# A change to a kernel

A Trainium2 kernel in Tile. Each change is traced through the code before it is run; then its result is given, and at the end why.

## The inputs

From the reference program:

~~~python
D_MODEL = 1024
BATCH = 1
SEQ = 256
DEPTH = 2
N_MIXERS = 2
HEAD_DIM = 64
NSA_HEADS = D_MODEL // HEAD_DIM
NSA_KV_GROUPS = 4
NSA_HEADS_PER_GROUP = NSA_HEADS // NSA_KV_GROUPS
CMP_BLOCK = 32
CMP_STRIDE = 16
CMP_HIDDEN = 256
SLC_BLOCK = 64
SLC_TOPK = 16
WINDOW = 512
Q_BLOCK = 128
N_BRANCHES = 3
NSA_Q_WIDTH = NSA_HEADS * HEAD_DIM
NSA_KV_WIDTH = NSA_KV_GROUPS * HEAD_DIM
NSA_PROJ = NSA_Q_WIDTH + 2 * N_BRANCHES * NSA_KV_WIDTH + N_BRANCHES * NSA_HEADS
ROPE_THETA = 500000.0
ROPE_DIM = HEAD_DIM // 4
RWKV_HEAD_SIZE = 64
RWKV_HEADS = D_MODEL // RWKV_HEAD_SIZE
DECAY_LORA = 64
AAA_LORA = 64
MV_LORA = 32
GATE_LORA = 160
D_FF = 4 * D_MODEL
N_NSA = (DEPTH + N_MIXERS - 1) // N_MIXERS
N_RWKV = DEPTH // N_MIXERS
N_VRES = max(N_RWKV - 1, 0)
NORM_EPS = 1e-5
GN_EPS = 64e-5
NEG_INF = -1e30
SEL_FORCE = 1e30
kernel_name = "nsa_rwkv7_hybrid_trunk"
~~~

The reference program's inputs, by name, type and shape:

~~~text
x: float32 [1, 256, 1024]
norm_mix: float32 [2, 1024]
norm_mlp: float32 [2, 1024]
norm_final: float32 [1024]
mlp_w1: float32 [2, 1024, 4096]
mlp_w2: float32 [2, 4096, 1024]
nsa_w_in: float32 [1, 1024, 2608]
nsa_cmp_pe_k: float32 [1, 32, 64]
nsa_cmp_w1_k: float32 [1, 2048, 256]
nsa_cmp_w2_k: float32 [1, 256, 64]
nsa_cmp_pe_v: float32 [1, 32, 64]
nsa_cmp_w1_v: float32 [1, 2048, 256]
nsa_cmp_w2_v: float32 [1, 256, 64]
nsa_w_out: float32 [1, 1024, 1024]
rwkv_x_mix: float32 [1, 6, 1024]
rwkv_w_rkv: float32 [1, 3, 1024, 1024]
rwkv_w0: float32 [1, 1024]
rwkv_w1: float32 [1, 1024, 64]
rwkv_w2: float32 [1, 64, 1024]
rwkv_a0: float32 [1, 1024]
rwkv_a1: float32 [1, 1024, 64]
rwkv_a2: float32 [1, 64, 1024]
rwkv_g1: float32 [1, 1024, 160]
rwkv_g2: float32 [1, 160, 1024]
rwkv_k_k: float32 [1, 1024]
rwkv_k_a: float32 [1, 1024]
rwkv_r_k: float32 [1, 1024]
rwkv_ln_w: float32 [1, 1024]
rwkv_ln_b: float32 [1, 1024]
rwkv_w_out: float32 [1, 1024, 1024]
rwkv_v0: float32 [0, 1024]
rwkv_v1: float32 [0, 1024, 32]
rwkv_v2: float32 [0, 32, 1024]
~~~

## The kernel

This version passes the check below. Parts that the changes do not touch are left out, as marked.

~~~python
from contextlib import ExitStack
import numpy as np
import concourse.bass as bass
import concourse.tile as tile
from concourse import mybir
from concourse._compat import with_exitstack
F32 = mybir.dt.float32
F32R = mybir.dt.float32r
AF = mybir.ActivationFunctionType
ALU = mybir.AluOpType
AX = mybir.AxisListType
PSUM = bass.MemoryType.PSUM
D = 1024
S = 256
NT = S // 128
KT = D // 128
DFF = 4 * D
H = 16
DH = 64
G = 4
NCMP = 15
EPS = 1e-5
GN_EPS = 64e-5
SCALE = DH ** -0.5
NEG = -1e30
KAPPA = -0.5 * float(np.exp(-0.5))
C = 64
NCH = S // C
(V_GN0, V_GM0, V_GN1, V_GM1, V_MR, V_MW, V_MK, V_MV, V_MA, V_MG,
 V_A0, V_KK, V_KA, V_RK) = range(14)
NV = 14
NSA_ORDER = ("K a0 h0 h1 l2 q0 q1 q2 q3 h2 G l3 T0 s0 a1 h3 s1 w0 H q4 q5 q6 q7 w1 "
             "C0 T1 s2 C1 s3 s4 P0 v0 v1 w2 P1 v2 s5 w3 s6 w4 v3 w5 v4 v5 w6 s7 v6 w7 v7").split()
LAG = 2
TAIL = 4
NF = DFF // 128
NPERM, NMID, NSLOT = 12, 18, 29
def _mlp_order():
    o, done = [], 0
    for f in range(NF):
        o.append((0, f))
        if f >= LAG and done < NF - TAIL:
            o.append((1, done))
            done += 1
    return o + [(1, f) for f in range(done, NF)]
# ... lines 46 to 83 left out
CONST, COFF = _consts()
def _chunk_b(w, k0, c0):
    return w[k0 * 128:(k0 + 2) * 128, c0:c0 + 512].reshape(2, 128, 512).transpose(1, 0, 2).reshape(128, 1024)
def _chunk_a(w, c0):
    return w[:, c0:c0 + 128].reshape(8, 128, 128).transpose(1, 0, 2).reshape(128, 1024)
def _head_order():
    return [(2 * gp + s) * 4 + hg for gp in range(2) for hg in range(4) for s in range(2)]
def _prepare(i):
    i = {k: np.asarray(v) for k, v in i.items()}
# ... lines 93 to 105 left out
    def mlp(l):
        w2s = i["mlp_w2"][l].reshape(NF, 128, D)
        for j, f in _mlp_order():
            ch.append(w2s[f] if j else _chunk_a(i["mlp_w1"][l], f * 128))
    mlp(0)
    rkv = i["rwkv_w_rkv"][0]
# ... lines 112 to 117 left out
    def ktile(w):
        return f(w.reshape(-1, 128, w.shape[1]).transpose(1, 0, 2).reshape(128, -1))
# ... lines 120 to 139 left out
_INS = ["wb", "x", "wg", "cw1k", "cw1v", "cw2", "vecs", "l1", "w2", "a2", "g2", "rows", "cst"]
@with_exitstack
def trunk(ctx: ExitStack, tc: tile.TileContext, wb, x_in, wg, cw1k, cw1v, cw2, vecs_in, l1, w2, a2, g2, rows,
          cst_in, out, stage=99, dbg=None):
    nc = tc.nc
    mm = nc.tensor.matmul
    act = nc.scalar.activation
    V = nc.vector
    P = nc.gpsimd
    cons = ctx.enter_context(tc.tile_pool(name="cons", bufs=1))
    wpool = ctx.enter_context(tc.tile_pool(name="wpool", bufs=1))
    ps = ctx.enter_context(tc.tile_pool(name="ps", bufs=4, space=PSUM))
    x = cons.tile([128, NT, D], F32, name="x")
    cst = cons.tile([128, CONST.shape[1]], F32, name="cst")
    vec = cons.tile([128, vecs_in.shape[1]], F32, name="vec")
    def load_x(t):
        for cb in range(2):
            nc.sync.dma_start(x[:, t, cb * 512:(cb + 1) * 512], x_in[:, t, cb * 512:(cb + 1) * 512])
# ... lines 158 to 160 left out
    def cc(name, **kw):
        o, n = COFF[name]
        a = cst[:, o:o + n]
        if kw:
            pat = kw.pop("pat")
            a = a.rearrange(pat, **kw)
        return a
    def vcol(v, k):
        return vec[:, v * KT + k:v * KT + k + 1]
    ident = cc("ident")
    neg_half = cons.tile([128, NT], F32, name="neg_half")
    P.memset(neg_half, -0.5)
    act(cons.tile([128, NT], F32, name="warm"), neg_half, AF.Copy)
    def pmm(shape, name):
        return ps.tile(shape, F32, tag="mm", name=name)
    def pacc(name, shape=(128, 512)):
        return ps.tile(list(shape), F32, tag="acc", name=name)
    wnext = [0]
    def wchunk(pattern=None, alloc=None, **dims):
        n = wnext[0]
        wnext[0] += 1
        st = wpool.tile([128, 1024], F32, tag="wst", bufs=4, name=f"wst{n}")
        nc.sync.dma_start(st, wb[n])
        alloc = alloc or (lambda tag: wpool.tile([128, 1024], F32R, tag=tag, bufs=5, name=f"{tag}{n}"))
        wh = alloc("wh")
        act(wh, st, AF.Copy)
        wl = alloc("wl")
        V.tensor_tensor(wl, st, wh.bitcast(F32), op=ALU.subtract)
        if pattern is None:
            return wh, wl
# ... lines 191 to 195 left out
    def big(shape, name, dt=F32, lim=NSLOT, hi=False):
        i = next((j for j in free if hi and j >= NMID), None) or next(j for j in free if j < lim)
        free.remove(i)
        t_ = (cons if i < NPERM else slot_pool[i < NMID]).tile(shape, dt, tag=f"s{i}", name=name)
        held[id(t_)] = (i, t_)
        return t_
    def done(*tiles):
        for t_ in tiles:
            if isinstance(t_, list):
                done(*t_)
            else:
                free.append(held.pop(id(t_))[0])
    def halves(name, dt=F32, n=S, lim=NSLOT, hi=False):
        return [big([128, 4, n], f"{name}{i}", dt, lim, hi) for i in range(2)]
    def kt(h, k, n=1):
        return h[k // 4][:, k % 4] if n == 1 else h[k // 4][:, k % 4:k % 4 + n]
    def mm3(o, lh, ll, rh, rl, first, last):
        mm(o, lh, rh, start=first, stop=False)
        mm(o, lh, rl, start=False, stop=False)
        return mm(o, ll, rh, start=False, stop=last)
    def mean_sq(name, pool, scr=None):
        ms = pool.tile([128, NT], F32, name=f"ms_{name}")
        if scr is None:
            scr = pool.tile([128, D], F32, tag="scr", bufs=1, name=f"scr_{name}")
        for t in range(NT):
            act(scr, x[:, t], AF.Square, accum_out=ms[:, t:t + 1])
        V.tensor_scalar(ms, ms, 1.0 / D, EPS, op0=ALU.mult, op1=ALU.add)
        return ms
    def rsqrt(ms, name, pool):
        r = pool.tile([128, ms.shape[1]], F32, name=f"rs_{name}")
        P.tensor_tensor(r, ms, neg_half[:, :ms.shape[1]], op=ALU.pow)
        return r
    last_split = [None, None]
    def after_split():
        es = ExitStack()
        for i_ in last_split:
            es.enter_context(tc.issue_after(i_.ins))
        return es
    def transposed_split(src, gv, h, l, t, name, cbs=(0, 1)):
        sl = slice(t * 128, (t + 1) * 128)
        for k in (4 * cb for cb in cbs):
            p = pmm([128, 4, 128], f"{name}p")
            for j in range(4):
                nc.tensor.transpose(p[:, j], src[:, t, (k + j) * 128:(k + j + 1) * 128], ident)
            for j in range(4):
                hh = kt(h, k + j)[:, sl]
                last_split[0] = act(hh, p[:, j], AF.Copy, scale=vcol(gv, k + j))
                last_split[1] = V.scalar_tensor_tensor(kt(l, k + j)[:, sl], p[:, j], vcol(gv, k + j), hh.bitcast(F32),
                                                       op0=ALU.mult, op1=ALU.subtract)
    def gemm_b(hT, lT, evac, ncols, ahead=None):
        for _ in gemm_parts(hT, lT, evac, ncols, ahead):
            pass
    def gemm_parts(hT, lT, evac, ncols, ahead=None):
        for cb in range(ncols // 512):
            acc = [pacc(f"acc{t}") for t in range(NT)]
            for kh in range(4):
                wh, wl = ahead.pop(0) if ahead else wchunk("p (k c) -> p k c", k=2)
                for t in range(NT):
                    for k in range(2):
# ... lines 255 to 262 left out
    def out_proj(hT, lT, name, after, tail=TAIL, hold=(), own=2):
# ... lines 264 to 266 left out
        def slot(tag):
            extra.append(big([128, 1024], f"{name}{tag}", F32R))
            return extra[-1]
        def part(kh, cb, t):
            if (kh, cb) not in wch:
                with ExitStack() as he:
                    for x_ in hold[min(len(wch), len(hold) - 1)] if hold else ():
                        he.enter_context(tc.issue_after(x_))
                    wch[kh, cb] = wchunk("p (k c) -> p k c", slot if len(wch) >= 8 - own else None, k=2)
            if (t, cb) not in acc:
                acc[t, cb] = pacc(f"{name}a{t}{cb}")
# ... lines 278 to 290 left out
        for t in range(NT):
            rest = sorted(od[-tail:], key=lambda o: (o[0] > 1 and o[1] + 1, o)) if t else od[-tail:]
            for i, (kh, cb) in enumerate(rest):
                part(kh, cb, t)
# ... lines 295 to 300 left out
    def mlp_input(gv, name):
        h, l = halves(f"{name}h", F32R, lim=NMID), halves(f"{name}l", F32R, lim=NMID)
        return (h, l), lambda t, cb: transposed_split(x, gv, h, l, t, name, (cb,))
    def mlp(hl, name, after, early=lambda: None):
        h, l = hl
        with tc.tile_pool(name=f"mlp{name}", bufs=1) as mp:
            r2 = mp.tile([128, NT], F32, name=f"r2{name}")
            acc = [[pacc(f"mo{t}{cb}") for cb in range(2)] for t in range(NT)]
            qq, w2 = {}, {}
            def second(f, t, cbs=(0, 1)):
                qh, ql = qq[f]
                if f not in w2:
                  with after_split() if f < 2 else ExitStack():
                    w2[f] = wchunk(alloc=(lambda tag: mp.tile([128, 1024], F32R, name=f"t{tag}{f}")) if f >= NF - TAIL else None)
                w2h, w2l = w2[f]
                sl = slice(t * 128, (t + 1) * 128)
                for cb in cbs:
                    cs = slice(cb * 512, (cb + 1) * 512)
                    m_ = mm3(acc[t][cb], qh[:, sl], ql[:, sl], w2h[:, cs], w2l[:, cs], f == 0, f == NF - 1)
                return m_
            for j, f in _mlp_order():
# ... lines 322 to 324 left out
                elif not j:
                    with after_split() if f in (2, 3) else ExitStack():
                        w1h, w1l = wchunk("p (k c) -> p k c", k=8)
                    pu = pmm([128, S], "mu")
                    for k in range(KT):
                        mm3(pu, w1h[:, k], w1l[:, k], kt(h, k), kt(l, k), k == 0, k == KT - 1)
                    r = mp.tile([128, S], F32, name="mr", bufs=3)
                    act(r, pu, AF.Relu)
                    q = mp.tile([128, S], F32, name="mq", bufs=3)
                    act(q, r, AF.Square)
                    qh = mp.tile([128, S], F32R, name="mqh", bufs=TAIL + 2)
                    act(qh, q, AF.Copy)
                    ql = mp.tile([128, S], F32R, name="mql", bufs=TAIL + 2)
# ... lines 338 to 348 left out
            for t in range(NT):
                for cbs in ((0,), (1,)) if t else ((0, 1),):
                    with tc.issue_after(m_.ins) if t else ExitStack():
                        for f in range(NF - TAIL, NF):
                            m_ = second(f, t, cbs)
# ... lines 354 to 357 left out
    def nsa():
        with ExitStack() as es:
            pool = es.enter_context(tc.tile_pool(name="nsa", bufs=1))
            kc = [big([128, 2 * G, 2, DH], f"kc{t}") for t in range(NT)]
            ks = pool.tile([128, NT, 512], F32, name="ks")
            kw = pool.tile([128, NT, 512], F32, name="kw")
            q = pool.tile([128, NT, D], F32, name="q")
            gate = pool.tile([128, NT, 3, H], F32, name="gate")
            cosd = cc("cosd", pat="p (t d) -> p t d", t=NT)
            sind = cc("sind", pat="p (t d) -> p t d", t=NT)
            def rope(a, t, n):
                v = a[:, :n * DH].rearrange("p (h d) -> p h d", d=DH)
                u1 = pool.tile([128, n, 16], F32, tag="rope1", bufs=2, name="rope1")
                u2 = pool.tile([128, n, 16], F32, tag="rope2", bufs=2, name="rope2")
                c_ = cosd[:, t][:, None, :].to_broadcast([128, n, 16])
                V.tensor_tensor(u1, v[:, :, :16], c_, op=ALU.mult)
                V.tensor_tensor(u2[:, :, :8], v[:, :, 8:16], sind[:, t, :8][:, None, :].to_broadcast([128, n, 8]), op=ALU.mult)
                V.tensor_tensor(u2[:, :, 8:], v[:, :, :8], sind[:, t, 8:][:, None, :].to_broadcast([128, n, 8]), op=ALU.mult)
                V.tensor_tensor(v[:, :, :16], u1, u2, op=ALU.add)
# ... lines 377 to 385 left out
            def evac(cb, t, p):
                if cb == 0:
                    act(kc[t], p.rearrange("p (h d) -> p h d", d=DH)[:, :, None, :].to_broadcast([128, 2 * G, 2, DH]),
                        AF.Copy, scale=rstd[:, t:t + 1])
                    rope(kc[t].rearrange("p h a d -> p (h a d)"), t, 2 * G)
                    return
                dst = (None, ks[:, t], kw[:, t], q[:, t, :512], q[:, t, 512:])[cb]
                act(dst, p, AF.Copy, scale=rstd[:, t:t + 1])
                if cb < 3:
                    rope(dst, t, G)
                else:
                    rope(dst, t, 8)
            hT, lT = (lambda k, sl: kt(h, k)[:, sl]), (lambda k, sl: kt(l, k)[:, sl])
            gemm_b(hT, lT, evac, 1024, ahead)
            ahead += [wchunk("p (k c) -> p k c", k=2) for _ in range(4)]
            wgt = pool.tile([128, KT, 48], F32, name="wgt")
            nc.sync.dma_start(wgt, wg.rearrange("p (k c) -> p k c", k=KT))
            wgh = pool.tile([128, KT, 48], F32R, name="wgh")
            act(wgh, wgt, AF.Copy)
            wgl = pool.tile([128, KT, 48], F32R, name="wgl")
            V.tensor_tensor(wgl, wgt, wgh.bitcast(F32), op=ALU.subtract)
            def gates():
                pg = pmm([128, S], "pg")
                for k in range(KT):
                    mm3(pg[:48], wgh[:, k], wgl[:, k], kt(h, k), kt(l, k), k == 0, k == KT - 1)
                gT = pool.tile([128, S], F32, name="gT")
                act(gT[:48], pg[:48], AF.Copy)
                pg = pmm([128, NT, 48], "pgT")
                for t in range(NT):
                    nc.tensor.transpose(pg[:, t], gT[:48, t * 128:(t + 1) * 128], ident[:48, :48])
                hr = pool.tile([128, NT], F32, name="hr")
                V.tensor_scalar(hr, rstd, 0.5, None, op0=ALU.mult)
                for t in range(NT):
                    act(gate[:, t].rearrange("p b h -> p (b h)"), pg[:, t], AF.Tanh, scale=hr[:, t:t + 1])
                V.tensor_scalar(gate, gate, 0.5, 0.5, op0=ALU.mult, op1=ALU.add)
            kcb = pool.tile([128, 2, 32], F32, name="kcb")
            vcr = pool.tile([128, 2, 2, DH], F32, name="vcr")
            P.memset(kcb, 0.0)
            cp = pool
            w2t = cp.tile([128, 2, 2, DH], F32, name="w2t")
            nc.sync.dma_start(w2t, cw2.rearrange("p (a k d) -> p a k d", a=2, k=2))
            w1t, flat = [[], []], []
            def load_w1(i):
                for a, w1d in enumerate((cw1k, cw1v)):
                    w1t[a].append(cp.tile([128, 4, 256], F32, tag="w1t", bufs=4, name=f"w1t{a}{i}"))
                    nc.sync.dma_start(w1t[a][i], w1d[:, i * 1024:(i + 1) * 1024].rearrange("p (m c) -> p m c", m=4))
            load_w1(0)
            load_w1(1)
            for a in range(2):
                src = big([128, G, S], f"src{a}")
                for g in range(0, G, 2):
                    p = pmm([128, 2, S], "srcp")
                    for j in range(2):
                        for t in range(NT):
                            nc.tensor.transpose(p[:, j, t * 128:(t + 1) * 128],
                                                kc[t][:, a * G + g + j].rearrange("p a d -> p (a d)"), ident)
                    act(src[:64, g:g + 2, :], p[:64], AF.Copy)
                    V.tensor_copy(src[64:, g:g + 2, :S - 1], p[64:, :, 1:])
                fl = big([128, 16, G, 16], f"flat{a}")
                P.memset(fl[:, :, :, NCMP:], 0.0)
                flat.append(fl)
                for g in range(G):
                    sv = src[:, g, :]
                    s_ap = bass.AP(tensor=sv.tensor, offset=sv.offset, ap=[sv.ap[0], [2, 16], [16, NCMP]])
                    pe_ = vec[:, NV * KT + 16 * a:NV * KT + 16 * a + 16]
                    V.tensor_tensor(fl[:, :, g, :NCMP], s_ap, pe_[:, :, None].to_broadcast([128, 16, NCMP]), op=ALU.add)
                done(src)
            done(kc)
            gemm_b(hT, lT, lambda cb, t, p: evac(cb + 2, t, p), 512, ahead)
            ph = []
            def hidden(ms_):
                if not ph:
                    ph.append(pmm([128, 256], "ph"))
                for m in ms_:
                    for a in range(2):
                        mm(ph[0][a * 64:a * 64 + 64], flat[a][:, m].rearrange("p g n -> p (g n)"), w1t[a][m // 4][:, m % 4],
                           start=m == 0, stop=m == 15)
            u = cp.tile([128, 256], F32, name="gu")
            y = cp.tile([128, 256], F32, name="gy")
            def gelu():
                act(u, ph[0], AF.Copy)
                V.tensor_tensor(y, u, u, op=ALU.mult)
                V.tensor_scalar(y, y, 0.044715, 1.0, op0=ALU.mult, op1=ALU.add)
                V.tensor_tensor(y, y, u, op=ALU.mult)
                act(y, y, AF.Tanh, scale=float(np.sqrt(2.0 / np.pi)))
                V.tensor_scalar(y, y, 0.5, 0.5, op0=ALU.mult, op1=ALU.add)
                V.tensor_tensor(y, y, u, op=ALU.mult)
            hids = cp.tile([128, 2, 2, G, 16], F32, name="hids")
            ind2 = cc("ind2")
            def blocks():
                pht = pmm([128, 2, 128], "pht")
                for j in range(2):
                    nc.tensor.transpose(pht[:, j], y[:, j * 128:(j + 1) * 128], ident)
                V.tensor_copy(hids.rearrange("p j a g n -> p j (a g n)"), pht)
                hid = [hids[:, :, a] for a in range(2)]
                pk = pmm([128, G, 16], "pk")
                for s in range(2):
                    for j in range(2):
                        mm(pk[s * 64:(s + 1) * 64].rearrange("p g n -> p (g n)"), w2t[:, 0, j], hid[0][:, j].rearrange("p g n -> p (g n)"), start=j == 0, stop=j == 1)
                for s in range(2):
                    V.tensor_copy(kcb[s * 64:(s + 1) * 64, :, s * 16:(s + 1) * 16],
                                  pk[s * 64:(s + 1) * 64].rearrange("p (a b) n -> p a b n", b=2)[:, :, s, :])
                for gp in range(2):
                    hr_ = cp.tile([128, 2, 4, 32], F32, name="hrep", bufs=2)
                    V.tensor_copy(hr_, hid[1][:, :, 2 * gp:2 * gp + 2, :].rearrange("p j a n -> p j (a n)")[:, :, None, :]
                                  .to_broadcast([128, 2, 4, 32]))
                    pv = pmm([128, DH], "pv")
                    for j in range(2):
                        mm(pv, hr_[:, j].rearrange("p h n -> p (h n)"), w2t[:, 1, j], start=j == 0, stop=j == 1)
                    for s in range(2):
                        V.tensor_scalar(vcr[:, gp, s], pv, ind2[:, s:s + 1], None, op0=ALU.mult)
            att = es.enter_context(tc.tile_pool(name="att", bufs=1))
            qT, kT = [], []
            def keys():
                for gp in range(2):
                    kT.append(big([128, 2, 2, S], f"kT{gp}"))
                    for s in range(2):
                        P.memset(kT[gp][(1 - s) * 64:(2 - s) * 64, s], 0.0)
                    p = pmm([128, 2, S], "kTp")
                    for b, kk in enumerate((ks, kw)):
                        for t in range(NT):
                            nc.tensor.transpose(p[:, b, t * 128:(t + 1) * 128], kk[:, t, gp * 128:(gp + 1) * 128], ident)
                    for s in range(2):
                        V.tensor_copy(kT[gp][s * 64:(s + 1) * 64, s], p[s * 64:(s + 1) * 64])
            def queries(i):
                qT.append(big([128, 4, S], f"qT{i}"))
                for k in range(4 * i, 4 * i + 4, 2):
                    p = pmm([128, 2, S], "qTp")
                    for j in range(2):
                        for t in range(NT):
                            nc.tensor.transpose(p[:, j, t * 128:(t + 1) * 128], q[:, t, (k + j) * 128:(k + j + 1) * 128], ident)
                    act(qT[i][:, k % 4:k % 4 + 2], p, AF.Copy)
            cm = cc("cmask")
            oh, ol = [], []
            def scores(pr):
                gp, hg = divmod(pr, 4)
                st = att.tile([128, 3, 2, 2, 2], F32, name="st", bufs=3)
                es_ = []
                S0s = pmm([128, 2, 2, 128], "S0")
                for s in range(2):
                    S0 = S0s[:, s]
                    mm(S0, qT[gp][:, hg, 0:128], kT[gp][:, s, :, :128], start=True, stop=True)
                    S1 = pmm([128, 2, S], "S1")
                    mm(S1, qT[gp][:, hg, 128:256], kT[gp][:, s], start=True, stop=True)
                    e0 = att.tile([128, 2, 128], F32, name="e0", bufs=5)
                    e1 = att.tile([128, 2, S], F32, name="e1", bufs=5)
                    for t, e, p, m in ((0, e0, S0, cm[:, 128:]), (1, e1, S1, cm)):
                        for b in range(2):
                            V.tensor_tensor_reduce(out=e[:, b], in0=p[:, b], in1=m, op0=ALU.add, op1=ALU.min, scale=-SCALE,
                                                   scalar=3.0e38, accum_out=st[:, 0, s, t, b:b + 1])
                    for t, e in ((0, e0), (1, e1)):
                        for b in range(2):
                            act(e[:, b], e[:, b], AF.Exp, scale=-1.0, bias=st[:, 0, s, t, b:b + 1],
                                accum_out=st[:, 1, s, t, b:b + 1])
                    es_.append((e0, e1))
                V.reciprocal(st[:, 2], st[:, 1])
                for s in range(2):
                    V.tensor_tensor(st[:, 2, s], st[:, 2, s], gate[:, :, 1:3, 2 * pr + s], op=ALU.mult)
                return st, es_
            def weigh(pr, st, es_):
                pt0 = []
                p1 = pacc("p1").rearrange("p (s b q) -> p s b q", s=2, b=2)
                for s in range(2):
                    e0, e1 = es_[s]
                    for t, e in ((0, e0), (1, e1)):
                        for b in range(2):
                            V.tensor_scalar(e[:, b], e[:, b], st[:, 2, s, t, b:b + 1], None, op0=ALU.mult)
                    p0 = pacc("p0").rearrange("p (b q) -> p b q", b=2)
                    for b in range(2):
                        nc.tensor.transpose(p0[:, b, :128], e0[:, b], ident)
                        nc.tensor.transpose(p0[:, b, 128:], e1[:, b, :128], ident)
                        nc.tensor.transpose(p1[:, s, b], e1[:, b, 128:], ident)
                    pt = att.tile([128, 2, S], F32, name="pt0", bufs=4)
                    act(pt, p0, AF.Copy)
                    pt0.append(pt)
                pt1 = att.tile([128, 2, 2, 128], F32, name="pt1", bufs=2)
                V.tensor_copy(pt1, p1)
                return pt0, pt1
            def values(pr, pt0, pt1):
                gp, hg = divmod(pr, 4)
                po = pacc("po")
                mm(po[:, :S], vcr[hg * 32:(hg + 1) * 32, gp].rearrange("p s d -> p (s d)"),
                   pcT[hg * 32:(hg + 1) * 32, gp, :], start=True, stop=False)
                for b, vv in enumerate((ks, kw)):
                    for s in range(2):
                        vs = slice(256 + (2 * gp + s) * DH, 256 + (2 * gp + s + 1) * DH)
                        mm(po[s * 64:(s + 1) * 64, :S], vv[:, 0, vs], pt0[s][:, b], start=False, stop=False)
                    for s in range(2):
                        vs = slice(256 + (2 * gp + s) * DH, 256 + (2 * gp + s + 1) * DH)
                        mm(po[s * 64:(s + 1) * 64, 128:S], vv[:, 1, vs], pt1[:, s, b], start=False, stop=b == 1)
                act(kt(oh, pr), po[:, :S], AF.Copy)
                V.tensor_tensor(kt(ol, pr), po[:, :S], kt(oh, pr).bitcast(F32), op=ALU.subtract)
            pcT = att.tile([128, 2, S], F32, name="pcT")
            cneg = cc("cneg", pat="p (t n) -> p t n", t=NT)
            cval = cc("cvalid", pat="p (t n) -> p t n", t=NT)
            ce = [None, None]
            def compressed_scores(gp):
                sc = pmm([128, NT, 8, 16], "sc")
                for t in range(NT):
                    for j in range(4):
                        mm(sc[:, t, 2 * j:2 * j + 2].rearrange("p a n -> p (a n)"), qT[gp][:, j, t * 128:(t + 1) * 128],
                           kcb[:, gp], start=True, stop=True)
                ce[gp] = att.tile([128, NT, 8, 16], F32, name=f"ce{gp}")
                for t in range(NT):
                    V.tensor_tensor(ce[gp][:, t], sc[:, t], cneg[:, t][:, None, :].to_broadcast([128, 8, 16]), op=ALU.add)
            def compressed(gp):
                e = ce[gp]
                st = att.tile([128, 2, NT, 8], F32, name=f"cst_{gp}")
                V.tensor_reduce(st[:, 0], e, axis=AX.X, op=ALU.max)
                V.tensor_tensor(e, e, st[:, 0][:, :, :, None].to_broadcast([128, NT, 8, 16]), op=ALU.subtract)
                act(e, e, AF.Exp, scale=SCALE)
                V.tensor_reduce(st[:, 1], e, axis=AX.X, op=ALU.add)
                V.reciprocal(st[:, 1], st[:, 1])
                V.tensor_tensor(st[:, 1], st[:, 1], gate[:, :, 0, gp * 8:gp * 8 + 8], op=ALU.mult)
                V.tensor_tensor(e, e, st[:, 1][:, :, :, None].to_broadcast([128, NT, 8, 16]), op=ALU.mult)
                for t in range(NT):
                    V.tensor_tensor(e[:, t], e[:, t], cval[:, t][:, None, :].to_broadcast([128, 8, 16]), op=ALU.mult)
                p = pacc("pcp", [128, NT, 128])
                for t in range(NT):
                    nc.tensor.transpose(p[:, t], e[:, t].rearrange("p h n -> p (h n)"), ident)
                V.tensor_copy(pcT[:, gp], p.rearrange("p t q -> p (t q)"))
            sc_, we_ = {}, {}
            for o in NSA_ORDER:
                i = int(o[1:] or 0)
                if o[0] == "q":
                    if i % 4 == 0:
                        part = gemm_parts(hT, lT, lambda cb, t, p, n=i // 4: evac(3 + n, t, p), 512, ahead)
                    next(part)
                    if i == 7:
                        done(h, l)
                elif o[0] == "a":
                    ahead += [wchunk("p (k c) -> p k c", k=2) for _ in range(4)]
                elif o[0] == "l":
                    load_w1(i)
                elif o[0] == "h":
                    hidden(range(4 * i, 4 * i + 4))
                    if i == 3:
                        done(flat)
                        gelu()
                elif o[0] == "H":
                    blocks()
                elif o[0] == "G":
                    gates()
                elif o[0] == "K":
                    keys()
                elif o[0] == "T":
                    queries(i)
                elif o[0] == "C":
                    compressed_scores(i)
                elif o[0] == "P":
                    compressed(i)
                elif o[0] == "s":
                    sc_[i] = scores(i)
                elif o[0] == "w":
                    we_[i] = weigh(i, *sc_.pop(i))
                elif o[0] == "v":
                    if not oh:
                        oh, ol = halves("oh", F32R), halves("ol", F32R)
                    values(i, *we_.pop(i))
            done(qT, kT)
            hl, after = mlp_input(V_GM0, "m0")
            for _ in out_proj(lambda k, sl: kt(oh, k)[:, sl], lambda k, sl: kt(ol, k)[:, sl], "no", after):
                pass
            done(oh, ol)
            return hl
    def rwkv_weights():
        l1a = big([128, KT, 2, 64], "l1a")
        nc.sync.dma_start(l1a.rearrange("p k v c -> p (k v c)"), l1[:, :KT * 128])
        g1 = [big([128, 4, 160], f"g1{i}") for i in range(2)]
        for i in range(2):
            nc.sync.dma_start(g1[i], l1[:, KT * 128 + i * 640:KT * 128 + (i + 1) * 640].rearrange("p (k c) -> p k c", k=4))
        m1a = big([128, KT, 2, 64], "m1a")
# ... lines 658 to 663 left out
    def rwkv_input(wts):
# ... lines 665 to 671 left out
        ms = cons.tile([128, NT, 2], F32, name="rms")
        rs = cons.tile([128, NT], F32, name="rrs")
# ... lines 674 to 676 left out
        def lora(t):
            sl, s1 = slice(t * 128, (t + 1) * 128), slice(t * 128 + 1, (t + 1) * 128 + 1)
            for k in range(KT):
                mm(lo["pl"][:, sl], l1a[:, k].rearrange("p v c -> p (v c)"), kt(hn, k)[:, s1], start=k == 0, stop=False)
                mm(lo["pl"][:, sl], m1a[:, k].rearrange("p v c -> p (v c)"), kt(dx, k)[:, sl], start=False, stop=k == KT - 1)
        def lora_g(t):
            sl, s1 = slice(t * 128, (t + 1) * 128), slice(t * 128 + 1, (t + 1) * 128 + 1)
            for k in range(KT):
                mm(lo["pg"][:, t], kt(hn, k)[:, s1], kt(g1, k), start=k == 0, stop=False)
                mm(lo["pg"][:, t], kt(dx, k)[:, sl], kt(m1g, k), start=False, stop=k == KT - 1)
        def after(t, cb_):
# ... lines 688 to 692 left out
            for cb in range(2):
                cs = slice(cb * 512, (cb + 1) * 512)
                act(xs[t][:, cs], x[:, t, cs], AF.Square, scale=1.0 / 32, accum_out=ms[:, t, cb:cb + 1])
            V.scalar_tensor_tensor(rs[:, t:t + 1], ms[:, t, 0:1], EPS, ms[:, t, 1:2], op0=ALU.add, op1=ALU.add)
            P.tensor_tensor(rs[:, t:t + 1], rs[:, t:t + 1], neg_half[:, 0:1], op=ALU.pow)
            act(xs[t][:, :512], x[:, t, :512], AF.Copy, scale=rs[:, t:t + 1])
            V.tensor_scalar(xs[t][:, 512:], x[:, t, 512:], rs[:, t:t + 1], None, op0=ALU.mult)
            o = t * 128
            for i in range(2):
                p = pmm([128, 4, 128], "hnp")
                for j in range(4):
                    nc.tensor.transpose(p[:, j], xs[t][:, (4 * i + j) * 128:(4 * i + j + 1) * 128], ident)
# ... lines 705 to 715 left out
    def mixed_split(hd, v, h, l, k, t=None):
        hn, dx = hd
        nk, sl = (2, slice(0, S)) if t is None else (4, slice(t * 128, (t + 1) * 128))
        n = sl.stop - sl.start
        xi = cons.tile([128, nk, n], F32, tag="xi", bufs=2, name="xi")
        for j in range(nk):
            V.scalar_tensor_tensor(xi[:, j], kt(dx, k + j)[:, sl], vcol(v, k + j), kt(hn, k + j)[:, sl.start + 1:sl.stop + 1],
                                   op0=ALU.mult, op1=ALU.add)
        hh, ll = kt(h, k, nk)[:, :, sl], kt(l, k, nk)[:, :, sl]
        act(hh, xi, AF.Copy)
        V.tensor_tensor(ll, xi, hh.bitcast(F32), op=ALU.subtract)
    def rwkv(inp):
        hn, dx, xkh, xkl, w2t, a2t, lo = inp
        with ExitStack() as es:
            pool = es.enter_context(tc.tile_pool(name="rw", bufs=1))
            sms = ExitStack()
            sm = sms.enter_context(tc.tile_pool(name="rw1", bufs=1))
            slot_pool[0] = pool
            free.extend(range(NMID, NSLOT))
            hk = pool.tile([128, 3, KT], F32, name="hk")
# ... lines 736 to 738 left out
            rki = pool.tile([128, KT, H], F32, name="rki")
# ... lines 740 to 744 left out
            def split(v, name):
                h, l = halves(name + "h", F32R), halves(name + "l", F32R)
                for k in range(0, KT, 2):
                    mixed_split((hn, dx), v, h, l, k)
                return h, l
            wa = sm.tile([128, 2, S], F32, name="wa")
# ... lines 751 to 755 left out
            for t in range(NT):
                for cb in range(2):
                    cs = slice(cb * 512, (cb + 1) * 512)
                    p = pacc("pz")
                    mm(p, wT[:, t * 128:(t + 1) * 128], w2t[:, cs], start=True, stop=True)
                    act(ld[t][:, cs], p, AF.Tanh, scale=0.5)
                    V.tensor_scalar(ld[t][:, cs], ld[t][:, cs], KAPPA, KAPPA, op0=ALU.mult, op1=ALU.add)
            done(w2t)
            gT = pool.tile([128, 2, S], F32, name="gT")
            gs = sm.tile([128, NT, 160], F32, tag="gs", bufs=1, name="gs")
# ... lines 766 to 773 left out
            def gemm_a(hT, lT, evac):
                for f in range(KT):
                    wh, wl = wchunk("p (k c) -> p k c", k=8)
                    p = pmm([128, S], "pa")
                    for k in range(KT):
                        mm3(p, wh[:, k], wl[:, k], kt(hT, k), kt(lT, k), k == 0, k == KT - 1)
                    evac(f, p)
# ... lines 781 to 786 left out
            AR = [big([128, 2, NCH, 2, C], f"AR{i}") for i in range(4)]
            BK = [big([128, 2, NCH, 2, C], f"BK{i}") for i in range(4)]
            kh = halves("kh")
            E = [big([128, 4, NCH, C + 1], f"E{i}") for i in range(2)]
            rr = halves("rr")
            rn = pool.tile([128, 32], F32, name="rn")
            rnB = pool.tile([128, 32], F32, name="rnB")
            F = pool.tile([128, NCH - 1, KT], F32, name="F")
            cen = cc("cen")
            par = cc("par")
            def rows_of(k):
                return slice(0, 64) if k < 4 else slice(64, 128)
            def four(a):
                return a.rearrange("p (c t) -> p c t", c=NCH)
            pn = pacc("pn", [128, NCH, 4, 2])
            def key_tile(k):
                kk, th1 = kt(kr, k), sm.tile([128, S], F32, tag="th1", bufs=2, name="th1")
                th = sm.tile([128, S], F32, tag="th", bufs=2, name="th")
                pa = pacc("pa2", [128, S])
                mm(pa, a2t[64:, k * 128:(k + 1) * 128], aT[64:], start=True, stop=True)
                act(th, pa, AF.Tanh, scale=0.5, bias=hk[:, 0, k:k + 1])
                pc = pacc("pc", [128, NT, 2, C + 1])
                for t in range(NT):
                    mm(pc[:, t].rearrange("p c t -> p (c t)"), ld[t][:, k * 128:(k + 1) * 128], cen, start=True, stop=True)
                e_ = kt(E, k)
                act(e_, pc.rearrange("p a c t -> p (a c) t"), AF.Exp)
                Ei = sm.tile([128, NCH, C + 1], F32, tag="Ei", bufs=2, name="Ei")
                act(Ei, pc.rearrange("p a c t -> p (a c) t"), AF.Exp, scale=-1.0)
                sq = sm.tile([128, S], F32, tag="sq", bufs=2, name="sq")
                act(sq, kk, AF.Square, scale=vcol(V_KK, k))
                for c in range(NCH):
                    mm(pn[rows_of(k), c, k % 4], sq[:, c * C:(c + 1) * C], par, start=True, stop=True)
                iB = k // 4
                bk, ar = BK[k // 2][:, k % 2], AR[k // 2][:, k % 2]
# ... lines 821 to 827 left out
            LB = big([128, 32, 32], "LB")
            LO = big([128, 32, 32], "LO")
            def low_blocks(k0):
                r0 = rows_of(k0).start
                for s in range(2):
                    rs = slice(s * 64, (s + 1) * 64)
                    p = pacc("pL", [128, NCH, 2, C])
                    for c in range(NCH):
                        for j in range(2):
                            mm(p[rows_of(k0), c, j], BK[k0 // 2][rs, j, c, k0 // 4], AR[k0 // 2][rs, j, c, 0], start=True, stop=True)
                    def out_(t_, r_):
                        return t_[r_].rearrange("p (c k s) t -> p c k s t", c=NCH, k=4)[:, :, k0 % 4:k0 % 4 + 2, s]
# ... lines 840 to 857 left out
            sm = es.enter_context(tc.tile_pool(name="rw2", bufs=1))
# ... lines 859 to 865 left out
            VS = [big([128, H, DH], f"VS{c}") for c in range(NCH)]
            def v_evac(cb, t, p):
                act(vt[t][:, cb * 512:(cb + 1) * 512], p, AF.Copy)
                for c in range(2):
                    nc.scalar.dma_start(VS[2 * t + c][rows_of(4 - 4 * cb), 8 * cb:8 * cb + 8].rearrange("p h d -> p (h d)"),
                                        vt[t][64 * c:64 * c + 64, cb * 512:(cb + 1) * 512])
                    P.memset(VS[2 * t + c][rows_of(4 * cb), 8 * cb:8 * cb + 8], 0.0)
# ... lines 873 to 875 left out
            def products(c, at_once=False):
                M = [big([128, KT, 2 * C], f"M{c}{i}", hi=True) for i in range(2)]
                def step(s, k0):
                    rs = slice(s * 64, (s + 1) * 64)
                    p = pacc("pM", [128, 4, 2 * C])
                    for j in range(4):
                        k = k0 + j
                        mm(p[:, j], BK[k // 2][rs, k % 2, c].rearrange("p a s -> p (a s)"),
                           AR[k // 2][rs, k % 2, c].rearrange("p a s -> p (a s)"), start=True, stop=True)
                    V.tensor_tensor(M[s][:, k0:k0 + 4], p, mmask[:, None, :].to_broadcast([128, 4, 2 * C]), op=ALU.mult)
                steps = [(lambda s=s, k0=k0: step(s, k0)) for k0 in range(0, KT, 4) for s in range(2)]
# ... lines 887 to 891 left out
            gw = [wpool.tile([128, 1024], F32, tag="wst", bufs=4, name=f"gw{i}") for i in range(2)]
            nc.sync.dma_start(gw[0], g2[:128])
            nc.sync.dma_start(gw[1][:32], g2[128:])
            def gate_gemm(t):
                sl = slice(t * 128, (t + 1) * 128)
                for cb in range(2):
                    cs = slice(cb * 512, (cb + 1) * 512)
                    p = pacc("pg2")
                    mm(p, gT[:, 0, sl], gw[0][:, cs], start=True, stop=False)
                    mm(p, gT[:32, 1, sl], gw[1][:32, cs], start=False, stop=True)
                    act(g[t][:, cs], p, AF.Copy)
            def key_rows(c):
                for k0 in range(0, KT, 4):
                    p = pacc("pKB", [128, 4, 128])
                    for j in range(4):
                        nc.tensor.transpose(p[:, j], BK[(k0 + j) // 2][:, j % 2, c].rearrange("p a s -> p (a s)"), ident)
                    act(KB[c][:, 2 * k0:2 * k0 + 8].rearrange("p h d -> p (h d)"), p.rearrange("p a b -> p (a b)"), AF.Copy)
            Ms = {0: products(0, True)[0]}
            gate_gemm(0)
            V.transpose(Lb.rearrange("p s t -> p t s"), LB.rearrange("p h t -> p t h"))
            V.tensor_tensor(Lb, Lb, rnB[:, None, :].to_broadcast([128, 32, 32]), op=ALU.mult)
            done(LB)
            KB = [big([128, H, DH], f"KB{c}") for c in range(2)]
            for i in range(31):
                n, m_ = i + 1, 31 - i
                for a in (slice(0, n // 2), slice(n // 2, n)) if n > 4 else (slice(0, n),):
                    sh = [128, a.stop - a.start, m_]
                    V.tensor_tensor(pd[:, a, :m_], Tb[:, a, i][:, :, None].to_broadcast(sh),
                                    Lb[:, i, n:][:, None, :].to_broadcast(sh), op=ALU.mult)
                for a in (slice(0, n // 2), slice(n // 2, n)) if n > 4 else (slice(0, n),):
                    V.tensor_tensor(Tb[:, a, n:], Tb[:, a, n:], pd[:, a, :m_], op=ALU.add)
            done(pd, Lb)
            KB.append(big([128, H, DH], "KB2"))
            TT = sm.tile([128, 32, C], F32, name="TT")
            V.transpose(T1.rearrange("p h s -> p s h"), Tb)
# ... lines 927 to 938 left out
            for r0, bl in jn:
                r1, r2 = slice(r0, r0 + 32), slice(r0 + 32, r0 + 64)
                pU = pmm([128, 16, 32], "pU")
                for j in range(bl.start, bl.stop):
                    mm(pU[r2, j - bl.start], LO[r1, j], T1[r1, j], start=True, stop=True)
                first = act(T1[r2, bl], pU[r2], AF.Copy)
            bon = pool.tile([128, NT, H], F32, name="bon")
            bonT = sm.tile([16, S], F32, name="bonT")
            pb = pacc("pb", [128, S])
            for i, (r0, bl) in enumerate(jn):
                r1, r2 = slice(r0, r0 + 32), slice(r0 + 32, r0 + 64)
                pT = pmm([128, 16, 32], "pT")
                for j in range(bl.start, bl.stop):
                    t_ = mm(pT[r1, j - bl.start], T1[r2, j], TT[r2, j, 32:], start=True, stop=True)
                V.tensor_copy(TT[r1, bl, 32:], pT[r1])
                with tc.issue_after(t_.ins):
# ... lines 955 to 963 left out
            def gates():
                rowt = [big([128, D], f"rowt{j}") for j in range(2)]
                for j in range(2):
                    nc.scalar.dma_start(rowt[j], bass.AP(tensor=rows.tensor, offset=rows.offset + (1 + j) * D, ap=[[0, 128], [1, D]]))
                for t in range(NT):
                    bg = vt[t].rearrange("p (h d) -> p h d", d=DH)
                    P.tensor_tensor(bg, bg, bon[:, t][:, :, None].to_broadcast([128, H, DH]), op=ALU.mult)
                    P.tensor_tensor(vt[t], vt[t], rowt[1], op=ALU.add)
                    P.tensor_tensor(vt[t], vt[t], g[t], op=ALU.mult)
                    P.tensor_tensor(g[t], g[t], rowt[0], op=ALU.mult)
                done(rowt)
            st = [big([128, 2, KT, DH], f"St{i}") for i in range(3)]
            St = st
            whole = big([128, 2, KT, DH], "whole")
            for t_ in (st[1], st[2], st[0]):
                P.memset(t_, 0.0)
            Zt = sm.tile([128, 4, 4, DH], F32, name="Zt")
            P.memset(Zt, 0.0)
            gst = sm.tile([128, NT, H], F32, name="gst")
# ... lines 983 to 985 left out
            def groups(c):
                for k0 in (0, 4):
                    for s in range(2):
                        yield (s, range(k0, k0 + 4), slice(k0, k0 + 4), slice(s * 64, (s + 1) * 64), rows_of(k0),
                               VS[c].rearrange("p (k s) d -> p k s d", s=2)[:, :, s], St[c % 3][:, s])
            def right_sides(c, M):
                for i, (s, kr_, ks_, rs, bs, vs, S0) in enumerate(groups(c)):
                    pz = pmm([128, 4, DH], "pZ")
                    for j, k in enumerate(kr_):
                        mm(pz[bs, j], M[s][:, k, :C], vs[:, k], start=True, stop=c == 0)
                        if c:
                            mm(pz[bs, j], AR[k // 2][:, k % 2, c, 0], S0[:, k], start=False, stop=True)
                    act(Zt[bs, i], pz[bs], AF.Copy)
            def solve(c):
                for i, (s, kr_, ks_, rs, bs, vs, S0) in enumerate(groups(c)):
                    pq = pmm([128, 4, DH], "pQ")
                    for j, k in enumerate(kr_):
                        mm(pq[bs, j], TT[:, c * 8 + 2 * (k % 4) + s], Zt[:, i, j], start=True, stop=True)
                    act(vs[bs, ks_], pq[bs], AF.Copy)
            def next_state(c):
                S0, S1 = St[c % 3], St[(c + 1) % 3]
                for k0 in (0, 4):
                    ks_ = slice(k0, k0 + 4)
                    pS = pmm([128, 4, DH], "pS")
                    if c:
                        mm(pS, ident, whole[:, c % 2, ks_], start=True, stop=False)
                    for s in range(2):
                        for j in range(4):
                            h = 2 * (k0 + j) + s
                            mm(pS[s * 64:s * 64 + 64, j], KB[c][:, h], VS[c][:, h], start=c == 0, stop=c == 0 or j == 3)
                    for s in range(2):
                        rs = slice(s * 64, s * 64 + 64)
                        st_done[c] = V.tensor_tensor(S1[rs, s, ks_], pS[rs], F[rs, c, ks_][:, :, None].to_broadcast([64, 4, DH]), op=ALU.mult)
                    if c < NCH - 2:
                        V.tensor_tensor(whole[:, (c + 1) % 2, ks_], pS, F[:, c, ks_][:, :, None].to_broadcast([128, 4, DH]), op=ALU.mult)
                done(KB[c])
            def output(c, M, y_):
                for s, kr_, ks_, rs, bs, vs, S0 in groups(c):
                    py = pacc("pY", [128, 4, DH])
                    yb = slice(64 * (c % 2), 64 * (c % 2) + 64)
                    for j, k in enumerate(kr_):
                        mm(py[yb, j], M[s][:, k, C:], vs[:, k], start=True, stop=c == 0)
                        if c:
                            mm(py[yb, j], AR[k // 2][:, k % 2, c, 1], S0[:, k], start=False, stop=True)
                    act(y_[yb].rearrange("p (k s d) -> p k s d", s=2, d=DH)[:, ks_, s], py[yb], AF.Copy)
                done(M, VS[c])
# ... lines 1032 to 1055 left out
            def more(c):
                Ms[c], steps = products(c)
                for f in steps:
                    f()
                if c == NCH - 1:
                    done(BK)
            def out_of(c):
                if c % 2 == 0:
                    y.append(big([128, D], f"y{c // 2}"))
                output(c, Ms[c], y[c // 2])
            for o in "Z0 M1 Q0 S0 Y0 Z1 Q1 M3 S1 M2 Y1 Z2 G Q2 S2 N0 Z3 Q3 Y2 Y3".split():
                if o[0] == "N":
                    oh, ol = halves("yTh", F32R, hi=True), halves("yTl", F32R, hi=True)
                    hl, after = mlp_input(V_GM1, "m1")
                    out = out_proj(lambda k, sl: kt(oh, k)[:, sl], lambda k, sl: kt(ol, k)[:, sl], "ro", after, tail=8, own=3, hold=[(first.ins,)] * 2 + [(first.ins, st_done[0].ins)])
                    next(out)
                    group_norm(0, y[0])
                elif o == "G":
                    gates()
                else:
                    c = int(o[1])
                    {"M": more, "Z": lambda c: right_sides(c, Ms[c]), "Q": solve, "S": next_state, "Y": out_of}[o[0]](c)
            done(AR, st, whole)
            next(out)
            group_norm(1, y[1])
# ... lines 1081 to 1085 left out
    def final():
        gf = big([128, D], "gf")
        P.dma_start(gf, bass.AP(tensor=rows.tensor, offset=rows.offset, ap=[[0, 128], [1, D]]))
        scr = big([128, D], "scrf")
        xg = [big([128, D], f"xg{t}") for t in range(NT)]
        ms = cons.tile([128, NT, 2], F32, name="fms")
        rs = cons.tile([128, NT], F32, name="frs")
        def after(t, cb):
            cs = slice(cb * 512, (cb + 1) * 512)
            act(scr[:, cs], x[:, t, cs], AF.Square, accum_out=ms[:, t, cb:cb + 1])
            V.tensor_tensor(xg[t][:, cs], x[:, t, cs], gf[:, cs], op=ALU.mult)
            r = rs[:, t:t + 1]
            if not cb:
                V.tensor_scalar(ms[:, t, 0:1], ms[:, t, 0:1], 1.0 / D, EPS, op0=ALU.mult, op1=ALU.add)
# ... lines 1100 to 1108 left out
    slot_pool[1] = ctx.enter_context(tc.tile_pool(name="mid", bufs=1))
    free.extend(range(NPERM, NMID))
    wts, got = [], []
    def then():
        r, after = rwkv_input(wts[0])
        got.append(r)
        return after
    if stage >= 3:
        mlp(hl, "0", then, lambda: wts.append(rwkv_weights()))
    if stage >= 4:
        hl = rwkv(got[0])
    if stage >= 9:
        mlp(hl, "1", final)
    else:
        if stage >= 5:
            mlp(hl, "1", lambda: lambda t, cb: None)
        for t in range(NT):
            nc.sync.dma_start(out[:, t], x[:, t])
_OUT = [128, NT, D]
def kernel(**inputs):
    import concourse.bacc as _bacc
    from concourse.bass_utils import run_bass_kernel_spmd as _run
    arrays = _prepare(inputs)
    nc = _bacc.Bacc("TRN2", target_bir_lowering=False, num_devices=1)
    args = [nc.dram_tensor(f"in_{n}_dram", arrays[n].shape, F32, kind="ExternalInput").ap() for n in _INS]
    out = nc.dram_tensor("out_0_dram", _OUT, F32, kind="ExternalOutput").ap()
    with tile.TileContext(nc, schedule_with_timeline_sim=True) as tc:
        trunk(tc, *args, out)
    r = _run(nc, [{f"in_{n}_dram": arrays[n] for n in _INS}], core_ids=[0])
    y = r.results[0]["out_0_dram"]
    return np.ascontiguousarray(y.transpose(1, 0, 2)).reshape(1, S, D)
~~~

## The check

Each version is built for the chip and then run in the instruction-level simulator with its race detector on. The run must end, and the outputs must be finite and agree with the reference within bounds. A version can fail by a data race, a semaphore race, a deadlock, NaN or inf, wrong values, a read of memory that it has not written, or a refusal by the build. The simulator fills memory that was never written with NaN and refuses most reads of bytes that still belong to an earlier tile. Tile gives a tile its slot at its first write; tiles of one tag take their slots in the order in which the code first writes them, while other ready work may be reordered; a deadlock over slots is found when the kernel is built.

## Change 1, to the kernel above

~~~diff
--- before.py
+++ after.py
@@ -498,15 +498,12 @@
             qT, kT = [], []
             def keys():
                 for gp in range(2):
-                    kT.append(big([128, 2, 2, S], f"kT{gp}"))
-                    for s in range(2):
-                        P.memset(kT[gp][(1 - s) * 64:(2 - s) * 64, s], 0.0)
+                    kT.append(big([128, 2, S], f"kT{gp}"))
                     p = pmm([128, 2, S], "kTp")
                     for b, kk in enumerate((ks, kw)):
                         for t in range(NT):
                             nc.tensor.transpose(p[:, b, t * 128:(t + 1) * 128], kk[:, t, gp * 128:(gp + 1) * 128], ident)
-                    for s in range(2):
-                        V.tensor_copy(kT[gp][s * 64:(s + 1) * 64, s], p[s * 64:(s + 1) * 64])
+                    V.tensor_copy(kT[gp], p)
             def queries(i):
                 qT.append(big([128, 4, S], f"qT{i}"))
                 for k in range(4 * i, 4 * i + 4, 2):
@@ -521,12 +518,16 @@
                 gp, hg = divmod(pr, 4)
                 st = att.tile([128, 3, 2, 2, 2], F32, name="st", bufs=3)
                 es_ = []
-                S0s = pmm([128, 2, 2, 128], "S0")
+                S0s = [pmm([128, 2, 128], "S0") for _ in range(2)]
+                S1s = [pmm([128, 2, S], "S1") for _ in range(2)]
+                for s, t in ((0, 0), (1, 1), (0, 1), (1, 0)):
+                    rs = slice(s * 64, (s + 1) * 64)
+                    if t:
+                        mm(S1s[s], qT[gp][rs, hg, 128:256], kT[gp][rs], start=True, stop=True)
+                    else:
+                        mm(S0s[s], qT[gp][rs, hg, 0:128], kT[gp][rs, :, :128], start=True, stop=True)
                 for s in range(2):
-                    S0 = S0s[:, s]
-                    mm(S0, qT[gp][:, hg, 0:128], kT[gp][:, s, :, :128], start=True, stop=True)
-                    S1 = pmm([128, 2, S], "S1")
-                    mm(S1, qT[gp][:, hg, 128:256], kT[gp][:, s], start=True, stop=True)
+                    S0, S1 = S0s[s], S1s[s]
                     e0 = att.tile([128, 2, 128], F32, name="e0", bufs=5)
                     e1 = att.tile([128, 2, S], F32, name="e1", bufs=5)
                     for t, e, p, m in ((0, e0, S0, cm[:, 128:]), (1, e1, S1, cm)):
@@ -549,7 +550,7 @@
                     e0, e1 = es_[s]
                     for t, e in ((0, e0), (1, e1)):
                         for b in range(2):
-                            V.tensor_scalar(e[:, b], e[:, b], st[:, 2, s, t, b:b + 1], None, op0=ALU.mult)
+                            P.tensor_scalar(e[:, b], e[:, b], st[:, 2, s, t, b:b + 1], None, op0=ALU.mult)
                     p0 = pacc("p0").rearrange("p (b q) -> p b q", b=2)
                     for b in range(2):
                         nc.tensor.transpose(p0[:, b, :128], e0[:, b], ident)
~~~

### Trace

1. The hunks in order.
 - `keys()`: `kT[gp]` becomes `[128, 2, S]` (2 KiB a partition, was 4). Two `P.memset` and two half copies become one `V.tensor_copy(kT[gp], p)`.
 - `scores()`: `S0s` becomes two "mm" tiles of `[128, 2, 128]`, and `S1s` is two of `[128, 2, S]`. Four K=64 matmuls run in the order (0,0), (1,1), (0,1), (1,0). The reading loop takes `S0, S1 = S0s[s], S1s[s]`.
 - `weigh()`: the in-place scale of `e` moves from `V.tensor_scalar` to `P.tensor_scalar`.

2. Is every byte of `kT[gp]` written? `p` is `[128, 2, 256]`. The transposes write `p[:, b, t*128:(t+1)*128]` for b, t in {0,1}. Each input is `kk[:, t, gp*128:(gp+1)*128]`, 128x128, so all 128 partitions and 512 columns are filled. The copy has 512 elements on both sides. The reads `kT[gp][rs]` and `kT[gp][rs, :, :128]` stay inside it. Closed by `V.tensor_copy(kT[gp], p)`.

3. Are the values the same? Before, `kT[gp][:, s]` held rows s*64..s*64+63 of `p` and zeros in the other 64 rows. The full contraction with `qT[gp][:, hg, ...]` was therefore the sum over rows `rs`. Now both operands are cut to `rs`, giving the same products without the zeros. Indices for gp=0, s=1: rows 64..127, `[64, 128]` stationary, `[64, 2, 256]` moving, 512 columns, output `[128, 2, 256]`. For S0 it is `[64, 2, 128]`, 256 columns. The last pair, pr=7, has gp=1, hg=3, which is in range. Other readers of `kT`: only `done(qT, kT)`, which pops by id, and the ids still match what `big` stored.

4. Does a smaller tile in a `big` slot break the tag? Slots of one tag are sized to the largest, and `g1` already puts a 640-column tile in them. The change only shrinks a request, so space in these slots cannot grow.

5. PE legality. Both operands start at partition 0 or 64, as with `a2t[64:, ...]` against `aT[64:]` in the printed code. The Trainium skill's TensorE page asks that the row tile match the start partitions of the operands, at 0/32/64/96. The output starts at partition 0 with 128 columns of weights. Closed.

6. Can two row tiles write one bank at once? The skill's PSUM page says that two TensorE writes from different row tiles of one tiling mode into one bank x quadrant collide, and queue order does not prevent it. Row tile 0 writes S0s[0] and S1s[0]; row tile 64 writes S1s[1] and S0s[1]. These are four separate tiles, each padded to one bank: 1 KiB padded, and exactly 2 KiB. Sharing a bank would need slot reuse, and a reused slot waits for the `V.tensor_tensor_reduce` reads of the old tile, which wait for its matmul. Had the old single `S0s` been kept, both row tiles would have met in one bank; `S0s = [pmm([128, 2, 128], "S0") for _ in range(2)]` closes that.

7. Accumulation bits. Each matmul is a lone `start=True, stop=True` group in its own bank, so no other group is cleared.

8. PSUM space. "mm" has 4 slots and "acc" 4, so 8 banks, unchanged. But `scores` now uses four "mm" tiles instead of three, and `ph` is held from h0 to h3. In `NSA_ORDER` s0 lies between h2 and h3. Does s0 deadlock with three slots? First writes: S0s[0] takes slot a, S1s[1] takes b, S0s[1] takes c, and S1s[0] finds none free.
 The readers of S0s[0] are the s=0, t=0 reductions. They need S0s[0], `cm`, an `e0` slot and `st`, and nothing of S1s[0]. They precede every reduction that reads S1s[0]. After b=0 and b=1 slot a is free, S1s[0] is written, and the t=1 reductions follow. Then s=1 reads b and c. No cycle; PE merely stalls.
 A fixed rotation of slots is also excluded: with `ph` held, `pg`, `pgT`, two `qTp`, S0 and S1 were already written in the passing version, and slots come from the free pool.

9. After s0: h3 writes the slot already held by `ph`, `gelu()` reads it with `act(u, ph[0], AF.Copy)`, and it is freed. s1 then has four slots. `blocks` comes later and its tiles follow in order.

10. The middle, "s2 C1 s3 s4 P0 v0 v1 w2". `e0` has 5 buffers: s2 takes 2, s3 takes 2, s4's s=0 takes the fifth. s4's s=1 reductions wait until w2 transposes an `e0` of s2. Meanwhile S0s[1] and S1s[1] of s4 hold two "mm" slots. Does w2 need "mm"? P0 uses `pacc("pcp")`, v0 and v1 use `pacc("po")`, w2 uses `pacc("p1")` and `pacc("p0")`: none does. w2 needs two `pt0` buffers of four, freed by v0 and v1, whose inputs are w0, w1 and P0. All progress without s4's second half.
 s5 before w3 is alike: w3 uses only "acc", and `st` for s5 reuses the buffer that w2 released. At the end, s7 before w7 adds nothing new, as "v6" precedes w7 and uses "acc".

11. `P.tensor_scalar`: operands are `e[:, b]` in SBUF (`att` pool) and `st[:, 2, s, t, b:b + 1]`, a `[128, 1]` F32 in SBUF. No PSUM operand, so the GpSimd restriction is met. The multiply is fp32. Could the Q7 cores race? Consecutive Pool instructions here touch distinct `e[:, b]` and each core serves its own partitions; `st` comes from VectorE and the transposes on PE read the result, both cross-engine dependencies that Tile tracks and covers with semaphores. Sharing ports with VectorE costs time only.

12. Pool neighbours and the removed memsets. No line waits on the removed `P.memset`, and `kT` has no zero half left to be relied on. Could a Pool instruction queued ahead block the scale? In this section the other Pool work is memsets on `kcb` and `fl`, which complete on their own, and the `pow` in `rsqrt`, which waits only for `ms` and `neg_half`. `wchunk` is partly left out; its printed part uses ACT, Vector and sync only.

13. Weighing. The riskiest new access is the fourth "mm" tile of s0 while `ph` is held, closed by S0s[0] being read first and independently; next is the pair of row tiles, closed by separate banks. A small doubt remains about the builder's acceptance of the scalar operand on GpSimd. No fault was found; the forecast is that the version passes.

Verdict before the run: it passes the check (chance of passing: 90 in 100).

### Result

The version passed the check. It also gave the right result on a Trainium2 chip.

## Why change 1 passed

A near version failed with a data race:

~~~text
PsumBankConflict: PSUM bank conflict (core 0): PE WRITE(S0_668) and the earlier PE WRITE(S0_668) both use PSUM bank 0, partitions 0-31, and nothing orders them: the earlier instruction is PE instruction #299 and engine PE is only synchronized with PE instructions through #294. PSUM collision: two Tensor Engine matmuls from different row tiles (stationary operands at SBUF partitions 0 and 64, tiling mode 64x128) write the same PSUM bank quadrant (partitions 0-127 and 0-127) without ordering. The PE array runs different row tiles of one tiling mode concurrently; on trn2 this is NRT error 1004 (PSUM_COLLISION) at 4 or more fp32 columns per matmul and silently wrong sums at 1-2 columns.
[cut]
~~~

From that version to this one:

~~~diff
--- before.py
+++ after.py
@@ -519,5 +519,5 @@
                 st = att.tile([128, 3, 2, 2, 2], F32, name="st", bufs=3)
                 es_ = []
-                S0s = pmm([128, 2, 2, 128], "S0")
+                S0s = [pmm([128, 2, 128], "S0") for _ in range(2)]
                 S1s = [pmm([128, 2, S], "S1") for _ in range(2)]
                 for s, t in ((0, 0), (1, 1), (0, 1), (1, 0)):
@@ -526,7 +526,7 @@
                         mm(S1s[s], qT[gp][rs, hg, 128:256], kT[gp][rs], start=True, stop=True)
                     else:
-                        mm(S0s[:, s], qT[gp][rs, hg, 0:128], kT[gp][rs, :, :128], start=True, stop=True)
+                        mm(S0s[s], qT[gp][rs, hg, 0:128], kT[gp][rs, :, :128], start=True, stop=True)
                 for s in range(2):
-                    S0, S1 = S0s[:, s], S1s[s]
+                    S0, S1 = S0s[s], S1s[s]
                     e0 = att.tile([128, 2, 128], F32, name="e0", bufs=5)
                     e1 = att.tile([128, 2, S], F32, name="e1", bufs=5)
~~~

The riskiest place is `scores`. Its four K=64 matmuls alternate row tiles, because `rs` starts at partition 0 for s=0 and at 64 for s=1. The PSUM page states the deciding rule: TensorE writes from different row tiles of one tiling mode into one bank x quadrant collide, and queue order does not separate them.

The line that holds is `S0s = [pmm([128, 2, 128], "S0") for _ in range(2)]`. Each S0 tile has 1 KiB of data and is padded to its own 2 KiB bank. The `S1s` tiles are 2 x 256 x 4 = 2048 bytes each. Row tiles 0 and 64 therefore write four different live tiles. Where a slot is reused, the reads of the old tile come first.

The near version kept one `S0s = pmm([128, 2, 2, 128], "S0")`, 2048 bytes, exactly one bank. Rows 0..63 wrote `S0s[:, 0]` and rows 64..127 wrote `S0s[:, 1]`. The message names this pair: two PE writes of `S0_668`, stationary operands at partitions 0 and 64, the earlier one #299 and PE ordered only through #294. The kernel before the change also shared one S0 bank, but its matmuls contracted all 128 rows, so there was no second row tile.

The trace in hindsight. The forecast was right. Step 6 decided it and named the fault that the near version showed.

Step 8 is false in "S0s[0] takes slot a, S1s[1] takes b, S0s[1] takes c, and S1s[0] finds none free". The pairs are (s, t), so (0, 1) writes `S1s[0]` third and (1, 0) writes `S0s[1]` fourth. With `ph` held, `S0s[1]` is the one that stalls. The s=0 reductions need only `S0s[0]` and `S1s[0]`, both already written, so there is still no cycle.

The pass settles the step 13 doubt over the scalar operand on GpSimd. Step 12 rests partly on left-out lines of `wchunk`.

To carry over. When full-height matmuls are cut into K=64 matmuls at partitions 0 and 64, check that no PSUM bank quadrant receives writes from both row tiles without a wait; disjoint columns of one bank do not suffice.
